# A change to a kernel

A Trainium2 kernel in raw Bass for eight cores. Each change is traced through the code before it is run; then its result is given, and at the end why.

## The inputs

From the reference program:

~~~python
D_MODEL = 1024
BATCH = 8
SEQ = 2048
DEPTH = 2
GRID_W = 64
CTX_LEN = 256
HEAD_DIM = 64
D_MIX = D_MODEL
A_WIDTH = D_MIX // 4
B_WIDTH = 3 * D_MIX // 8
C_WIDTH = D_MIX - A_WIDTH - B_WIDTH
A_BLOCKS = A_WIDTH // HEAD_DIM
B_HEADS = B_WIDTH // HEAD_DIM
C_HEADS = C_WIDTH // HEAD_DIM
CONV_W = 4
CONV_PAD_LEFT = 2
LRU_C = 8.0
GLA_RANK = 16
GLA_TAU = 16.0
CHUNK = 64
D_FF = 4 * D_MODEL
POS_BASE = 10000.0
EPS = 1e-6
SPLIT_SIZES = [A_WIDTH] * 2 + [B_WIDTH] * 4 + [GLA_RANK] + [C_WIDTH] * 4 + [C_HEADS] * 4
D_IN = sum(SPLIT_SIZES)
def setup_inputs(seed: int = 0) -> dict:
    key = jax.random.key(seed)
    ks = jax.random.split(key, 24)
    def nrm(k, shape, s):
        return s * jax.random.normal(k, shape, jnp.float32)
    x = nrm(ks[0], (BATCH, SEQ, D_MODEL), 1.0)
    c = nrm(ks[1], (BATCH, D_MODEL), 1.0)
    ctx = nrm(ks[2], (BATCH, CTX_LEN, D_MODEL), 1.0)
    c_ctx = nrm(ks[3], (D_MODEL,), 1.0)
    ada_w = nrm(ks[4], (DEPTH, D_MODEL, 6 * D_MODEL), D_MODEL ** -0.5)
    ada_b = nrm(ks[5], (DEPTH, 6 * D_MODEL), 0.01)
    norm1_g = 1.0 + nrm(ks[6], (DEPTH, D_MODEL), 0.02)
    norm2_g = 1.0 + nrm(ks[7], (DEPTH, D_MODEL), 0.02)
    w_in = nrm(ks[8], (DEPTH, D_MODEL, D_IN), D_MODEL ** -0.5)
    conv_w = nrm(ks[9], (DEPTH, CONV_W, A_WIDTH), CONV_W ** -0.5)
    conv_b = nrm(ks[10], (DEPTH, A_WIDTH), 0.01)
    lru_gate_w = nrm(ks[11], (DEPTH, 2, 2, A_BLOCKS, HEAD_DIM, HEAD_DIM), HEAD_DIM ** -0.5)
    lru_gate_b = nrm(ks[12], (DEPTH, 2, 2, A_WIDTH), 0.01)
    p = jax.random.uniform(ks[13], (DEPTH, 2, A_WIDTH), jnp.float32, 0.9, 0.999)
    lru_lambda = jnp.log(p) - jnp.log1p(-p)
    gla_w2 = nrm(ks[14], (DEPTH, 2, GLA_RANK, B_WIDTH), GLA_RANK ** -0.5)
    gla_b2 = 2.0 + nrm(ks[15], (DEPTH, 2, B_WIDTH), 0.1)
    i_bias = nrm(ks[16], (DEPTH, 2, C_HEADS), 0.1)
    f_bias = jnp.linspace(3.0, 6.0, C_HEADS, dtype=jnp.float32) + nrm(ks[17], (DEPTH, 2, C_HEADS), 0.1)
    mlstm_gate_b = jnp.stack([i_bias, f_bias], axis=2)
    head_norm_g = 1.0 + nrm(ks[18], (DEPTH, D_MIX), 0.02)
    w_out = nrm(ks[19], (DEPTH, D_MIX, D_MODEL), D_MIX ** -0.5)
    mlp_w1 = nrm(ks[20], (DEPTH, D_MODEL, D_FF), D_MODEL ** -0.5)
    mlp_w2 = nrm(ks[21], (DEPTH, D_FF, D_MODEL), D_FF ** -0.5)
    final_g = 1.0 + nrm(ks[22], (D_MODEL,), 0.02)
    return {"x": x, "c": c, "ctx": ctx, "c_ctx": c_ctx, "ada_w": ada_w, "ada_b": ada_b,
            "norm1_g": norm1_g, "norm2_g": norm2_g, "w_in": w_in, "conv_w": conv_w, "conv_b": conv_b,
            "lru_gate_w": lru_gate_w, "lru_gate_b": lru_gate_b, "lru_lambda": lru_lambda,
            "gla_w2": gla_w2, "gla_b2": gla_b2, "mlstm_gate_b": mlstm_gate_b, "head_norm_g": head_norm_g,
            "w_out": w_out, "mlp_w1": mlp_w1, "mlp_w2": mlp_w2, "final_g": final_g}
~~~

## The kernel

This version passes the check below. Parts that the changes do not touch are left out, as marked.

~~~python
import math
import numpy as np
import concourse.bass as bass
import concourse.mybir as mybir
from concourse.bass_utils import run_bass_kernel_spmd
F32 = mybir.dt.float32
BF16 = mybir.dt.bfloat16
I32 = mybir.dt.int32
AF = mybir.ActivationFunctionType
ALU = mybir.AluOpType
D = 1024
TL = 2048
TC = 256
T = TL + TC
# ... lines 15 to 35 left out
PC = {}
# ... lines 37 to 39 left out
    PC[_n] = (_o, _w)
# ... lines 41 to 98 left out
    def up(self, *key):
        self.n += 1
        self.counts[key] = self.n
        return self.sem, 1
# ... lines 103 to 106 left out
    def at(self, *key):
        return self.sem, (self.counts[key] if self.strict else self.counts.get(key, 0))
# ... lines 109 to 118 left out
CHUNKS = [(0, 256, 1)] + [(256 + 512 * i, 512, 0) for i in range(4)]
# ... lines 120 to 123 left out
NADA = 12
NU = 16
NR = 3
def ada_l(j):
    return j // NADA, j % NADA
def program(counts, strict):
# ... lines 130 to 143 left out
    at = [base]
    size = {F32: 4, BF16: 2, I32: 4}
    def tile(name, cols, dt=F32, off=None):
        if off is None:
            off = at[0]
            at[0] = off + (cols * size[dt] + 31) // 32 * 32
        assert off + cols * size[dt] <= nc.sbuf_usable_end, (name, off)
        return nc.alloc_sbuf_tensor_at(name, [128, cols], dt, offset=off)[:, :], off
    def v3(ap, b):
        return ap.rearrange('p (a b) -> p a b', b=b)
    def sig(name):
        return Sig(nc, name, counts, strict)
    IDf, _ = tile('IDf', 128)
    CB_, _ = tile('CB', 7 * 128, BF16); CB = v3(CB_, 128)
    IDb, MASKF, MASKB, ONESb, BLK64, EAb, EBb = [CB[:, i, :] for i in range(7)]
    MASKS = [MASKF, MASKB]
    PRM_, _ = tile('PRM', DEPTH * NPRM); PRM = v3(PRM_, NPRM)
    CCT, _ = tile('CCT', 16)
    CCb_, _ = tile('CCb', 16, BF16); CCb = v3(CCb_, 2)
    MOD_, _ = tile('MOD', DEPTH * 96); MOD = MOD_.rearrange('p (l a b) -> p l a b', l=DEPTH, b=2)
    A1_, _ = tile('A1', DEPTH * 16); A1 = A1_.rearrange('p (l a b) -> p l a b', l=DEPTH, b=2)
    A2_, _ = tile('A2', DEPTH * 16); A2 = A2_.rearrange('p (l a b) -> p l a b', l=DEPTH, b=2)
    EPSC, _ = tile('EPSC', 4)
    KAP_, _ = tile('KAP', DEPTH * 8); KAP = KAP_.rearrange('p (l a b) -> p l a b', l=DEPTH, b=2)
    NB_, _ = tile('NB', DEPTH * 18); NB = v3(NB_, 18)
    SS, _ = tile('SS', 4)
    SEL_, _ = tile('SEL', 12 * 128, BF16); SEL = v3(SEL_, 128)
    Wl_, _ = tile('Wl', 8 * 16, BF16); Wl = v3(Wl_, 16)
    W2_, _ = tile('W2', 768, BF16); W2 = W2_[0:16]
    BUF = [tile('BUF%d' % i, 8 * T, BF16) for i in range(2)]
    STREAM = [v3(b[0], T) for b in BUF]
    R = at[0]
    psum = nc.alloc_psum_tensor('psum', [128, 4096], F32)
    def ps(off, n, dt=F32, np_=128):
# ... lines 178 to 183 stand in the diff
    at[0] = R
    H2_, h2_off = tile('H2', 8 * 768, BF16); H2 = v3(H2_, 768)
    A1X, _ = tile('A1X', 8 * 768, BF16)
    RING = [tile('RING%d' % i, 4096, BF16)[0] for i in range(NR)]
    XT1_, _ = tile('XT1', 8 * 768)
    TM = [tile('TM%d' % i, 512)[0] for i in range(2)]
    TN = [tile('TN%d' % i, 512)[0] for i in range(2)]
    RS, _ = tile('RS', 768)
    XT0_, _ = tile('XT0', 8 * 768)
    XT = [v3(XT0_, 768), v3(XT1_, 768)]
# ... lines 194 to 196 left out
    LASTB = v3(tile('LASTB', 4 * T, F32, BUF[(DEPTH - 1 + 1) % 2][1])[0], T // 2)
# ... lines 198 to 202 left out
        return A1X[:, (f - 24) * 768 + o:(f - 24) * 768 + o + n]
    at[0] = h2_off
    Wx = [v3(tile('Wx%d' % i, 1024, BF16)[0], 128) for i in range(2)]
    Wga = [v3(tile('Wga%d' % i, 1024, BF16)[0], 128) for i in range(2)]
    GW_, _ = tile('GW', 1024, BF16); GW = v3(GW_, 128)
    W24_, _ = tile('W24', 8 * 120, BF16); W24 = v3(W24_, 120)
# ... lines 209 to 218 stand in the diff
    V1_, _ = tile('V1', NCH * 130, BF16); V1 = v3(V1_, 130)
    VA_, _ = tile('VA', T, BF16); VA = v3(VA_, 128)
    VB_, _ = tile('VB', T, BF16); VB = v3(VB_, 128)
    OUT, _ = tile('OUT', T); PL, _ = tile('PL', T)
    QDs = [tile('QD%d' % i, T, BF16)[0] for i in range(2)]
    KDs = [tile('KD%d' % i, T, BF16)[0] for i in range(2)]
    KTs = [v3(tile('KT0', T, BF16, qb_off)[0], 128), v3(tile('KT1', T, BF16, kb_off)[0], 128)]
# ... lines 226 to 235 left out
    at[0] = R + 12544
    XL_, _ = tile('XL', 8 * T); XL = v3(XL_, T)
    RSs = [tile('RSs%d' % i, 512)[0] for i in range(2)]
    TMPs = [tile('TMP%d' % i, 512)[0] for i in range(3)]
    CST, _ = tile('CST', NCST)
    PIDX = CST[:, 896:897]; RIDX = CST[:, 897:929]; CIDX = CST[:, 929:993]
    POSR_, _ = tile('POSR', 4 * 32); POSR = v3(POSR_, 32)
    POSC_, _ = tile('POSC', 4 * 64); POSC = v3(POSC_, 64)
    FRQ, _ = tile('FRQ', 2)
    PTI, _ = tile('PTI', 64, I32); PTF, _ = tile('PTF', 64); PTA = [tile('PTA%d' % i, 64)[0] for i in range(8)]
    assert at[0] <= wo_off + 4096
    at[0] = wo_off + 4096
    ST = [tile('ST%d' % i, D)[0] for i in range(3)]
    at[0] = BUF[1][1] + 2 * T * 2
    AW = [v3(tile('AW%d' % i, 4096, BF16)[0], 512) for i in range(3)]
    at[0] = BUF[1][1]
    MR = [tile('MR%d' % i, 512, F32, wo_off + i * 2048)[0] for i in range(2)]
    d_cst = sig('d_cst'); d_prm = sig('d_prm'); d_cc = sig('d_cc'); d_fg = sig('d_fg')
    d_st = [sig('d_st%d' % i) for i in range(3)]
    d_xs = sig('d_xs'); d_xt = [sig('d_xt%d' % i) for i in range(2)]; d_sp = [sig('d_sp%d' % i) for i in range(2)]
    d_aw = [sig('d_aw%d' % i) for i in range(3)]
    d_sel = sig('d_sel'); d_w2g = sig('d_w2g'); d_wl = sig('d_wl'); d_w24 = sig('d_w24'); d_gw = sig('d_gw')
    d_wx = [sig('d_wx%d' % i) for i in range(2)]; d_wga = [sig('d_wga%d' % i) for i in range(2)]
    d_wb = {(i, n): sig('d_wb%d%s' % (i, n)) for i in range(2) for n in 'qkvg'}
    d_wo = sig('d_wo'); d_bg = [sig('d_bg%d' % i) for i in range(DEPTH)]; d_ring = [sig('d_ring%d' % i) for i in range(NR)]
    d_out = [sig('d_out%d' % i) for i in range(2)]
    pe_x = sig('pe_x'); pe_ada = sig('pe_ada'); pe_norm = sig('pe_norm'); pe_lr = sig('pe_lr')
    pe_ga = sig('pe_ga'); pe_gp = sig('pe_gp'); pe_mlp = sig('pe_mlp'); pe_fin = sig('pe_fin')
    v_load = sig('v_load'); v_ada = sig('v_ada'); v_norm = sig('v_norm'); v_lr = sig('v_lr')
# ... lines 265 to 271 stand in the diff
        return a_ga if g < 2 else a_gp
    def grp_pe(g):
        return pe_ga if g < 2 else pe_gp
    def kind_of(g):
        return (g - 2) // 3
    def h_ready(l, c):
# ... lines 278 to 283 left out
    def sync_program(e):
        e.dma_start(out=CST, in_=cst_d).then_inc(*d_cst.landed())
        for l in range(DEPTH):
            e.dma_start(out=PRM[:, l, :], in_=prm_d[l]).then_inc(*d_prm.landed(l))
# ... lines 288 to 293 left out
        for c, (t0, n, _) in enumerate(CHUNKS):
# ... lines 295 to 315 left out
    def tensor_program(e):
        banks = Slots()
        def take(b, *freed):
            free(e, banks.swap(b, *freed))
        def chain(out, pairs):
            for i, (lhsT, rhs) in enumerate(pairs):
                inst = e.matmul(out, lhsT=lhsT, rhs=rhs, start=(i == 0), stop=(i == len(pairs) - 1))
            return inst
        e.wait_ge(*d_cst.at())
        e.wait_ge(*v_load.at('cb'))
        for it in range(NCH):
            e.wait_ge(*d_st[it % 3].at(it))
            for half in range(2):
                b = (it * 2 + half) % 4
                take(b, v_load, 'x', it, half)
                for q in range(4):
                    k = half * 4 + q
                    inst = e.transpose(ps(b * 512 + q * 128, 128), ST[it % 3][:, k * 128:(k + 1) * 128], IDf)
                inst.then_inc(*pe_x.up(it, half))
        e.wait_ge(*a_load.at('cc'))
        done = [0, 0]
# ... lines 337 to 354 stand in the diff
            pe, a = grp_pe(g), grp_a(g)
            e.wait_ge(*a.at('fsq', l, g))
            for c, (t0, n, _) in enumerate(CHUNKS):
                take(c % 4, a, 'fln', l, g, c)
                chain(ps(c % 4 * 512, n), [(BLK64, SQ[:, t0:t0 + n])]).then_inc(*pe.up('hn', l, g, c))
        ada(4)
        turn()
        for c, (t0, n, _) in enumerate(CHUNKS):
            e.wait_ge(*a_norm.at('sq', 0, c))
            take(c % 4, a_norm, 'ln', 0, c)
            chain(ps(c % 4 * 512, n), [(ONESb, STREAM[0][:, k, t0:t0 + n]) for k in range(8)]).then_inc(*pe_norm.up(0, c))
            ada(1)
        for l in range(DEPTH):
            HT = STREAM[l % 2]; Y = STREAM[(l + 1) % 2]
            def proj(W, M, c):
                t0, n, _ = CHUNKS[c]
                return [(W[:, k, 0:M], HT[:, k, t0:t0 + n]) for k in range(8)]
            e.wait_ge(*d_wl.at(l))
            for c, (t0, n, _) in enumerate(CHUNKS):
                e.wait_ge(*h_ready(l, c))
                take(c % 4, v_lr, 'lr', l, c)
                chain(ps(c % 4 * 512, n, np_=16), proj(Wl, 16, c)).then_inc(*pe_lr.up('lr', l, c))
            e.wait_ge(*d_w24.at(l))
            for c, (t0, n, _) in enumerate(CHUNKS):
                take((c + 1) % 4, v_lr, '24', l, c)
# ... lines 380 to 408 stand in the diff
                def nxt(*freed):
                    b = u[0] % 4
                    u[0] += 1
                    take(b, *freed)
                    return b * 512
                wb = WB[g % 2]
                e.wait_ge(*d_wb[g % 2, 'q'].at(l, g))
                for c, (t0, n, _) in enumerate(CHUNKS):
                    b = nxt(a_gp, 'q', l, g, c)
                    chain(ps(b, n), proj(wb['q'], 128, c)).then_inc(*pe_gp.up('q', l, g, c))
                e.wait_ge(*d_wb[g % 2, 'k'].at(l, g))
                for c, (t0, n, _) in enumerate(CHUNKS):
                    b = nxt(v_gp, 'k', l, g, c)
                    chain(ps(b, n), proj(wb['k'], 128, c)).then_inc(*pe_gp.up('k', l, g, c))
                e.wait_ge(*d_wb[g % 2, 'v'].at(l, g))
                for cb in range(0, NCH, 4):
                    b = nxt(v_gp, 'v1', l, g, cb)
                    for c in range(cb, min(cb + 4, NCH)):
                        inst = chain(ps(b + (c - cb) * 128, 128), [(HT[:, k, c * 128:(c + 1) * 128], wb['v'][:, k, :]) for k in range(8)])
                    inst.then_inc(*pe_gp.up('v', l, g, cb))
                for d in range(2):
                    if kd == 0:
                        if g == 2 and d == 0:
                            e.wait_ge(*d_w2g.at(l))
                        for c, (t0, n, _) in enumerate(CHUNKS):
                            b = nxt(a_gp, 'sp', l, g, d, c)
                            chain(ps(b, n), [(W2[:, d * 384 + (g - 2) * 128:d * 384 + (g - 1) * 128], LRT[:, t0:t0 + n])]).then_inc(*pe_gp.up('f', l, g, d, c))
                    else:
                        if l == 0 and g == 5 and d == 0:
                            e.wait_ge(*d_sel.at())
                        for c, (t0, n, _) in enumerate(CHUNKS):
                            b = nxt(a_gp, 'sp', l, g, d, c)
                            chain(ps(b, n), [(SEL[64:120, ((g - 5) * 2 + d) * 2 + 1, :], LRB[64:120, t0:t0 + n])]).then_inc(*pe_gp.up('f', l, g, d, c))
                        for c, (t0, n, _) in enumerate(CHUNKS):
                            b = nxt(v_gp, 'ig', l, g, d, c)
                            chain(ps(b, n), [(SEL[64:120, ((g - 5) * 2 + d) * 2, :], LRB[64:120, t0:t0 + n])]).then_inc(*pe_gp.up('i', l, g, d, c))
# ... lines 445 to 448 left out
                for d in range(2):
                    for cb in range(0, NCH, 4):
# ... lines 451 to 455 left out
                        for c in range(cb, min(cb + 4, NCH)):
                            inst = e.transpose(ps(b, 512, BF16)[:, (c - cb) * 128:(c - cb + 1) * 128], KDs[d][:, c * 128:(c + 1) * 128], IDb)
# ... lines 458 to 474 left out
                def outputs(d, i):
# ... lines 476 to 487 left out
                    s0, s1 = SCbs[d][:, i % 2, 0:128], SCbs[d][:, i % 2, 128:256]
                    inst = chain(ps(b * 512, 128), [(Sbs[d][:, i % 2, :], QDs[d][:, t]), (VA[:, c, :], s0), (VB[:, c, :], s1)])
                    if kd == 1:
                        if i > 0:
                            e.wait_ge(*g_gp.at('nsb', l, g, d, i - 1))
                        inst = chain(ps(b * 512 + 128, 128), [(nSbs[d][:, i % 2, :], QDs[d][:, t]), (EAb, s0), (EBb, s1)])
# ... lines 494 to 517 left out
            def after(p, f):
# ... lines 519 to 524 left out
                elif f % 5 == 2 and f // 5 < passes[p][1] // 128:
# ... lines 526 to 528 left out
                    for half in range(2):
                        b = 4 + j % 2 * 2 + half
                        take(b, a_fin if half else a_fin, 'sq', p, j)
                        for q in range(4):
                            inst = e.transpose(ps(b * 512 + q * 128, 128), XT[p % 2][:, half * 4 + q, j * 128:(j + 1) * 128], IDf)
# ... lines 534 to 538 left out
            for p, (p0, pn, subs) in enumerate(passes):
# ... lines 540 to 553 left out
                for q in range(4):
                    for f in range(32):
# ... lines 556 to 559 left out
                        for kt in range(2):
                            for s, (t0, n, _) in enumerate(subs):
# ... lines 562 to 566 left out
                                inst = e.matmul(ps(b * 512, n), lhsT=v3(RING[i % NR], 256)[:, f % 16, kt * 128:(kt + 1) * 128], rhs=a1t(l, f, t0 - p0, n),
# ... lines 568 to 579 left out
    def vector_program(e):
        def tt(out, in0, in1, op):
            return e.tensor_tensor(out=out, in0=in0, in1=in1, op=op)
        def ts(out, in0, s1, s2, op0, op1=None):
            if op1 is None:
                return e.tensor_scalar(out=out, in0=in0, scalar1=s1, scalar2=None, op0=op0)
            return e.tensor_scalar(out=out, in0=in0, scalar1=s1, scalar2=s2, op0=op0, op1=op1)
        def stt(out, in0, sc, in1, op0, op1):
            return e.scalar_tensor_tensor(out=out, in0=in0, scalar=sc, in1=in1, op0=op0, op1=op1)
        def scan(out, d0, d1, init):
            return e.tensor_tensor_scan(out=out, data0=d0, data1=d1, initial=init, op0=ALU.mult, op1=ALU.add)
# ... lines 591 to 600 left out
        for kk in range(8):
# ... lines 602 to 613 left out
            stt(ta, PTF[:, 0:n], -two_pi, ta, ALU.mult, ALU.add).then_inc(*v_load.up('a5', kk))
            e.wait_ge(*v_load.at('a5', kk))
            ts(ta, ta, 3.14159, -3.14159, ALU.min, ALU.max).then_inc(*v_load.up('ang', kk))
        for it in range(NCH):
            for half in range(2):
                e.wait_ge(*pe_x.at(it, half))
                pb = ps((it * 2 + half) % 4 * 512, 512)
                if it < 2:
                    e.tensor_copy(out=XL[:, half * 4:half * 4 + 4, it * 128:(it + 1) * 128], in_=v3(pb, 128)).then_inc(*v_load.up('x', it, half))
# ... lines 623 to 626 left out
                for q in range(4):
                    k = half * 4 + q
                    if k < 4:
                        pos = POSR[:, k, r0:r0 + 2].unsqueeze(2).broadcast_to([128, 2, 64])
                    else:
                        pos = POSC[:, k - 4, :].unsqueeze(1).broadcast_to([128, 2, 64])
                    inst = tt(v3(XL[:, k, it * 128:(it + 1) * 128], 64), v3(pb[:, q * 128:(q + 1) * 128], 64), pos, ALU.add)
                inst.then_inc(*v_load.up('x', it, half))
        def head_norm(l, g, OUT_, Y, RS_):
            v, a = grp_v(g), grp_a(g)
            for c, (t0, n, _) in enumerate(CHUNKS):
                r = RS_[c % 2][:, 0:n]
                e.wait_ge(*a.at('frs', l, g, c))
                tt(r, r, OUT_[:, t0:t0 + n], ALU.mult).then_inc(*v.up('fr', l, g, c))
                e.wait_ge(*v.at('fr', l, g, c))
                if g >= 2:
                    e.wait_ge(*a.at('g', l, g, c))
                stt(Y[:, g, t0:t0 + n], r, prm(l, 'hng', g), Y[:, g, t0:t0 + n], ALU.mult, ALU.mult).then_inc(*v.up('y', l, g, c))
        done = [0, 0]
        def ada(n, flush=False):
            for _ in range(n):
                j = done[0]
# ... lines 649 to 655 stand in the diff
        def turned():
            j = done[1]
# ... lines 658 to 664 stand in the diff
            o, _ = PC[nm]
            ts(AA[:, l], MOD[:, l, wh * 8:wh * 8 + 8, :], 1.0, None, ALU.add).then_inc(*v_ada.up(nm, l))
            e.wait_ge(*v_ada.at(nm, l))
            tt(AA[:, l], AA[:, l], PRM[:, l, o:o + 8].unsqueeze(2).broadcast_to([128, 8, 2]), ALU.mult).then_inc(*v_ada.up(nm + 's', l))
        for l in range(DEPTH):
            e.wait_ge(*d_prm.at(l))
            o, _ = PC['b2']
            ts(NB[:, l, 0:6], PRM[:, l, o:o + 6], -1.0, None, ALU.mult)
            o, _ = PC['mgf']
            ts(NB[:, l, 6:12], PRM[:, l, o:o + 6], -1.0, None, ALU.mult)
            e.wait_ge(*a_ada.at('kap', l))
            ts(KAP[:, l, :, 1], KAP[:, l, :, 0], -16.0, None, ALU.mult).then_inc(*v_ada.up('kap2', l))
            e.wait_ge(*v_ada.at('kap2', l))
            ts(KAP[:, l, :, 0], KAP[:, l, :, 0], -8.0, None, ALU.mult).then_inc(*v_ada.up('der', l))
        ada(4)
        turned()
        e.wait_ge(*v_ada.at('mod', 3))
        scales(0, A1, 'n1g', 1)
        e.wait_ge(*v_ada.at('n1gs', 0))
        for c, (t0, n, s_) in enumerate(CHUNKS):
            e.wait_ge(*a_norm.at('rs', 0, c))
            for k in range(8):
# ... lines 687 to 690 left out
                stt(TMPs[k % 3][:, 0:n], XL[:, k, t0:t0 + n], A1[:, 0, k, s_:s_ + 1], RSs[c % 2][:, 0:n], ALU.mult, ALU.mult).then_inc(*v_norm.up(0, c, k))
            ada(1)
        tn = Slots()
        tnn = 0
        for l in range(DEPTH):
            HT = STREAM[l % 2]; Y = STREAM[(l + 1) % 2]
# ... lines 697 to 704 left out
            for c, (t0, n, _) in enumerate(CHUNKS):
                e.wait_ge(*pe_lr.at('lr', l, c))
                e.tensor_copy(out=LRT[:, t0:t0 + n], in_=ps(c % 4 * 512, n, np_=16)).then_inc(*v_lr.up('lr', l, c))
            e.memset(LRB[64:128, :], 0.0).then_inc(*v_lr.up('z', l))
            for c, (t0, n, _) in enumerate(CHUNKS):
                e.wait_ge(*a_lr.at('24', l, c))
                pb = ps((c + 1) % 4 * 512, n)
# ... lines 712 to 764 stand in the diff
                scales(1, A1, 'n1g', 1)
                scales(1, A2, 'n2g', 4)
            for g in range(2, GROUPS):
                kd = kind_of(g)
                u = [5]
                def nxt():
# ... lines 771 to 773 left out
                for c, (t0, n, _) in enumerate(CHUNKS):
# ... lines 775 to 783 left out
                for d in range(2):
                    u[0] += 5
                    for c in range(NCH):
# ... lines 787 to 790 left out
                        scan(plc, ONESb, plc, 0.0).then_inc(*v_gp.up('sc', l, g, d, c))
                    for c, (t0, n, _) in enumerate(CHUNKS):
                        r = (c * 2 if kd == 0 else c) + 5
                        e.wait_ge(*a_gp.at('eq', l, g, d, c))
                        tt(QDs[d][:, t0:t0 + n], T1bs[(r + d) % 2][:, 0:n], Qb[:, t0:t0 + n], ALU.mult).then_inc(*v_gp.up('qd', l, g, d, c))
                        if kd == 0:
                            e.wait_ge(*a_gp.at('ek', l, g, d, c))
                            tt(KDs[d][:, t0:t0 + n], T1bs[(r + 1 + d) % 2][:, 0:n], Kb[:, t0:t0 + n], ALU.mult).then_inc(*v_gp.up('kd', l, g, d, c))
# ... lines 799 to 815 left out
                for d in range(2):
                    if kd == 1:
                        e.memset(nSbs[d], 0.0)
                    inst = e.memset(Sbs[d], 0.0)
# ... lines 820 to 849 left out
                def add(d, i):
# ... lines 851 to 923 left out
            for p, (p0, pn, subs) in enumerate(passes):
# ... lines 925 to 932 left out
                for q in range(4):
                    for kt in range(2):
                        k = 2 * q + kt
                        for s, (t0, n, s_) in enumerate(subs):
                            x = XT[p % 2][:, k, t0 - p0:t0 - p0 + n]
                            e.wait_ge(*pe_mlp.at('o', l, p, k, s))
                            stt(x, ps((4 + kt * 2 + s) * 512, n), MOD[:, l, 40 + k, s_:s_ + 1], x, ALU.mult, ALU.add).then_inc(*v_mlp.up('x', l, p, k, s))
# ... lines 940 to 946 left out
    def scalar_program(e):
        def act(out, in_, func, bias=None, scale=None):
            kw = {}
            if bias is not None:
                kw['bias'] = bias
            if scale is not None:
                kw['scale'] = scale
            return e.activation(out=out, in_=in_, func=func, **kw)
        e.wait_ge(*d_cc.at())
        act(CCb, v3(CCT, 2), AF.Silu).then_inc(*a_load.up('cc'))
        e.wait_ge(*v_load.at('frq', 1))
        act(FRQ, FRQ, AF.Exp, scale=-math.log(10000.0) / 256.0).then_inc(*a_load.up('frq'))
# ... lines 959 to 962 left out
        for l in range(DEPTH):
            e.wait_ge(*d_prm.at(l))
            o, _ = PC['lam']
            act(KAP[:, l, :, 0], PRM[:, l, o:o + 4], AF.Exp, scale=-1.0).then_inc(*a_ada.up('kap0', l))
            e.wait_ge(*a_ada.at('kap0', l))
            e.wait_ge(*v_load.at('eps'))
            act(KAP[:, l, :, 0], KAP[:, l, :, 0], AF.Ln, bias=EPSC[:, 1:2]).then_inc(*a_ada.up('kap', l))
        def head_norm(l, g, OUT_, SQ, RS_):
            a, v, pe = grp_a(g), grp_v(g), grp_pe(g)
            act(SQ, OUT_, AF.Square).then_inc(*a.up('fsq', l, g))
            for c, (t0, n, _) in enumerate(CHUNKS):
# ... lines 974 to 979 stand in the diff
        for c, (t0, n, s_) in enumerate(CHUNKS):
            e.wait_ge(*v_load.at('x', (t0 + n) // 128 - 1, 1))
            for k in range(8):
                inst = act(STREAM[0][:, k, t0:t0 + n], XL[:, k, t0:t0 + n], AF.Square)
            inst.then_inc(*a_norm.up('sq', 0, c))
# ... lines 985 to 988 left out
            act(rs, ps(c % 4 * 512, n), AF.Ln, bias=EPSC[:, 0:1], scale=1.0 / D).then_inc(*a_norm.up('ln', 0, c))
            e.wait_ge(*a_norm.at('ln', 0, c))
            act(rs, rs, AF.Exp, scale=-0.5).then_inc(*a_norm.up('rs', 0, c))
            for k in range(8):
                e.wait_ge(*v_norm.at(0, c, k))
                act(STREAM[0][:, k, t0:t0 + n], TMPs[k % 3][:, 0:n], AF.Identity, bias=MOD[:, 0, k, s_:s_ + 1]).then_inc(*a_norm.up('h', 0, c, k))
        tnn = 0
        rsu = None
        for l in range(DEPTH):
            HT = STREAM[l % 2]; Y = STREAM[(l + 1) % 2]
            e.wait_ge(*d_xs.at(4))
            e.wait_ge(*v_lr.at('z', l))
            for c, (t0, n, _) in enumerate(CHUNKS):
                pb = ps((c + 1) % 4 * 512, n)
# ... lines 1003 to 1050 stand in the diff
                u = [0]
                def nxt():
                    b = u[0] % 4
                    u[0] += 1
                    return b * 512
                e.wait_ge(*grp_v(g - 1).at('y', l, g - 1, 4))
                for c, (t0, n, _) in enumerate(CHUNKS):
                    e.wait_ge(*pe_gp.at('q', l, g, c))
                    act(Qb[:, t0:t0 + n], ps(nxt(), n), AF.Copy, scale=0.125).then_inc(*a_gp.up('q', l, g, c))
                u[0] += 10
                t1n = 0
                for d in range(2):
                    nb = NB[:, l, kd * 6 + (g - 2) % 3 * 2 + d:kd * 6 + (g - 2) % 3 * 2 + d + 1]
                    for c, (t0, n, _) in enumerate(CHUNKS):
# ... lines 1065 to 1068 left out
                        elif d == 1:
                            e.wait_ge(*v_gp.at('kd', l, g, 0, 4))
                        act(t, ps(nxt(), n), AF.Exp, bias=nb, scale=-1.0).then_inc(*a_gp.up('sp', l, g, d, c))
# ... lines 1072 to 1074 left out
                        act(PL[:, t0:t0 + n], t, AF.Ln, bias=EPSC[:, 1:2]).then_inc(*a_gp.up('pl', l, g, d, c))
                    e.wait_ge(*v_gp.at('sc', l, g, d, NCH - 1))
                    Pv = v3(PL, 128)
                    act(DECs[d], Pv[:, :, 127] if d == 0 else Pv[:, :, 0], AF.Exp, scale=-sc_).then_inc(*a_gp.up('dec', l, g, d))
                    for c, (t0, n, _) in enumerate(CHUNKS):
# ... lines 1080 to 1086 left out
                        act(T1bs[(r + d) % 2][:, 0:n], PL[:, t0:t0 + n], AF.Exp, scale=-sc_).then_inc(*a_gp.up('eq', l, g, d, c))
# ... lines 1088 to 1135 left out
            def squares(key, p, s, ks):
                t0, n, _ = passes[p][2][s]
                o = t0 - passes[p][0]
                for k in ks:
                    e.wait_ge(*v_mlp.at('xo' if key == '2' else 'x', l, p, k, s))
                    dst = H2[:, k, o:o + n] if key == '2' else Y[:, k, t0:t0 + n]
                    inst = act(dst, XT[p % 2][:, k, o:o + n], AF.Square)
# ... lines 1143 to 1156 left out
            def shifted(key, p, s, k):
# ... lines 1158 to 1161 left out
                sh = MOD[:, l, 24 + k, s_:s_ + 1] if key == '2' else MOD[:, l + 1, k, s_:s_ + 1]
# ... lines 1163 to 1243 left out
    def gpsimd_program(e):
# ... lines 1245 to 1249 left out
        def lru(l):
            e.dma_start(out=W24, in_=cols(wg24_d[l], 0, 120)).then_inc(*d_w24.landed(l))
            for a in range(2):
                e.dma_start(out=Wx[a], in_=cols(win_d[l], a * 128)).then_inc(*d_wx[a].landed(l))
                e.dma_start(out=Wga[a], in_=cols(win_d[l], 256 + a * 128)).then_inc(*d_wga[a].landed(l))
            e.dma_start(out=GW_, in_=gatew_d[l]).then_inc(*d_gw.landed(l))
# ... lines 1256 to 1267 left out
        def ada(js):
            for j in js:
                l, i = ada_l(j)
                if j >= 3:
                    e.wait_ge(*pe_ada.at('mm', j - 3))
                e.dma_start(out=AW[j % 3], in_=cols(adaw_d[l], i * 512, 512)).then_inc(*d_aw[j % 3].landed(j))
        ada(range(3))
        e.dma_start(out=SEL_, in_=sel_d).then_inc(*d_sel.landed())
        small(0)
        ada(range(3, 6))
        lru(0)
        ada(range(6, 12))
        e.wait_ge(*a_norm.at('h', 0, 4, 7))
# ... lines 1281 to 1291 stand in the diff
                lru(l)
# ... lines 1293 to 1298 stand in the diff
                kd = kind_of(g)
                mlp_weights(l, range(2 * g, 2 * g + 2))
                e.wait_ge(*grp_v(g - 1).at('y', l, g - 1, 4))
                e.wait_ge(*v_gp.at('v1', l, g, 16))
                e.tensor_copy(out=VA[:, :, 0:64], in_=V1[:, :, 0:64])
                e.tensor_copy(out=VB[:, :, 64:128], in_=V1[:, :, 64:128]).then_inc(*g_gp.up('vb', l, g))
                e.memset(OUT, 0.0).then_inc(*g_gp.up('oz', l, g))
# ... lines 1306 to 1308 left out
                def sb(d, i):
# ... lines 1310 to 1314 left out
                    e.tensor_tensor(out=Sbs[d][:, (i + 1) % 2, :], in0=SbFs[d][:, (i + 1) % 2, 0:128], in1=BLK64, op=ALU.mult).then_inc(*g_gp.up('sb', l, g, d, i))
                def nsb(d, i):
# ... lines 1317 to 1322 left out
                    e.tensor_scalar(out=nSbs[d][:, (i + 1) % 2, :], in0=BLK64, scalar1=Rsts[d][:, 128:129], scalar2=DECs[d][:, c:c + 1],
                                    op0=ALU.mult, op1=ALU.mult).then_inc(*g_gp.up('nsb', l, g, d, i))
                def add(d, i):
# ... lines 1326 to 1328 left out
                    if d == 1:
                        e.wait_ge(*g_gp.at('oa', l, g, 0, i))
                    elif i > 0:
                        e.wait_ge(*g_gp.at('oa', l, g, 1, i - 1))
                    else:
                        e.wait_ge(*g_gp.at('oz', l, g))
                    e.tensor_tensor(out=OUT[:, t], in0=OUT[:, t], in1=T2s[d][:, i % 2, :], op=ALU.add).then_inc(*g_gp.up('oa', l, g, d, i))
# ... lines 1336 to 1394 left out
~~~

## The check

Each version is built for the chip and then run in the instruction-level simulator with its race detector on. The run must end, and the outputs must be finite and agree with the reference within bounds. A version can fail by a data race, a semaphore race, a deadlock, NaN or inf, wrong values, a read of memory that it has not written, or a refusal by the build. The simulator fills memory that was never written with NaN and refuses most reads of bytes that still belong to an earlier tile.

## Change 1, to the kernel above

~~~diff
--- before.py
+++ after.py
@@ -178,6 +178,7 @@
         if dt == F32:
             return psum[0:np_, off:off + n]
         return psum[0:np_, off:off + (n + 1) // 2].bitcast(dt)[:, 0:n]
+    XP = psum[:, 256:256 + T]
     def prm(l, name, i=0):
         o, _ = PC[name]
         return PRM[:, l, o + i:o + i + 1]
@@ -209,10 +210,17 @@
     LRB, _ = tile('LRB', T, BF16); LRT = LRB[0:16]
     WB = [{n: v3(tile('WB%d%s' % (i, n), 1024, BF16)[0], 128) for n in 'qkvg'} for i in range(2)]
     GRP = at[0]
-    XA, _ = tile('XA', T); XCv, _ = tile('XCv', T); XCb, _ = tile('XCb', T, BF16)
-    AB, ab_off = tile('AB', T); BBf, _ = tile('BBf', T); H, _ = tile('H', T)
-    SQA, _ = tile('SQA', T, BF16, ab_off)
-    T1a, _ = tile('T1a', 512); T2a, _ = tile('T2a', 512); T1c, _ = tile('T1c', 512)
+    XC = []; XCb = []; Ha = []; SQA = []
+    for a in range(2):
+        t, off = tile('XC%d' % a, T); XC.append(t)
+        Ha.append(tile('Ha%d' % a, T, F32, off)[0])
+        t, off = tile('XCb%d' % a, T, BF16); XCb.append(t)
+        SQA.append(tile('SQA%d' % a, T, BF16, off)[0])
+    RA = [tile('RA%d' % d, T)[0] for d in range(2)]
+    IM = [tile('IM%d' % d, T)[0] for d in range(2)]
+    E2 = [tile('E2%d' % i, 512)[0] for i in range(2)]
+    TIo = [tile('TI%d' % i, 512) for i in range(2)]
+    TI = [t[0] for t in TIo]; RSA = [tile('RSA%d' % i, 512, F32, TIo[i][1])[0] for i in range(2)]
     assert at[0] <= MIXEND
     at[0] = GRP
     Qb, qb_off = tile('Qb', T, BF16); Kb, kb_off = tile('Kb', T, BF16)
@@ -265,7 +273,7 @@
     v_ga = sig('v_ga'); v_gp = sig('v_gp'); v_mlp = sig('v_mlp'); v_fin = sig('v_fin')
     a_load = sig('a_load'); a_ada = sig('a_ada'); a_norm = sig('a_norm'); a_lr = sig('a_lr')
     a_ga = sig('a_ga'); a_gp = sig('a_gp'); a_mlp = sig('a_mlp'); a_fin = sig('a_fin')
-    g_gp = sig('g_gp')
+    g_ga = sig('g_ga'); g_gp = sig('g_gp')
     def grp_v(g):
         return v_ga if g < 2 else v_gp
     def grp_a(g):
@@ -337,18 +345,18 @@
         def ada(n, flush=False):
             for _ in range(n):
                 j = done[0]
-                take(4, v_ada, 'row', j)
+                take(6, v_ada, 'row', j)
                 e.wait_ge(*d_aw[j % 3].at(j))
-                chain(ps(4 * 512, 512, np_=2), [(CCb[:, k, :], AW[j % 3][:, k, :]) for k in range(8)]).then_inc(*pe_ada.up('mm', j))
+                chain(ps(6 * 512, 512, np_=2), [(CCb[:, k, :], AW[j % 3][:, k, :]) for k in range(8)]).then_inc(*pe_ada.up('mm', j))
                 done[0] += 1
                 while done[1] < done[0] - (0 if flush else 1):
                     turn()
         def turn():
             j = done[1]
-            take(5, v_ada, 'mod', j)
+            take(7, v_ada, 'mod', j)
             e.wait_ge(*v_ada.at('row', j))
             for q in range(4):
-                inst = e.transpose(ps(5 * 512 + q * 2, 2), MR[j % 2][0:2, q * 128:(q + 1) * 128], IDf[0:2, 0:2])
+                inst = e.transpose(ps(7 * 512 + q * 2, 2), MR[j % 2][0:2, q * 128:(q + 1) * 128], IDf[0:2, 0:2])
             inst.then_inc(*pe_ada.up('tr', j))
             done[1] += 1
         def head_norm(l, g, SQ):
@@ -380,29 +388,39 @@
                 chain(ps((c + 1) % 4 * 512, n, np_=120), proj(W24, 120, c)).then_inc(*pe_lr.up('24', l, c))
             if l == 0:
                 ada(1)
-            for a in range(2):
+            def lru_in(a):
                 e.wait_ge(*d_wx[a].at(l))
                 for c, (t0, n, _) in enumerate(CHUNKS):
-                    take(c % 4, v_ga, 'xa', l, a, c)
-                    chain(ps(c % 4 * 512, n), proj(Wx[a], 128, c)).then_inc(*pe_ga.up('x', l, a, c))
+                    take(c, v_ga, 'cv', l, a, 4, 3)
+                    chain(XP[:, t0:t0 + n], proj(Wx[a], 128, c)).then_inc(*pe_ga.up('x', l, a, c))
+            def lru_gate_branch(a):
                 e.wait_ge(*d_wga[a].at(l))
                 for c, (t0, n, _) in enumerate(CHUNKS):
-                    b = (c + 1) % 4
-                    take(b, v_ga, 'g', l, a, c)
-                    chain(ps(b * 512, n), proj(Wga[a], 128, c)).then_inc(*pe_ga.up('g', l, a, c))
-                if l == 0:
-                    ada(2)
-                e.wait_ge(*a_ga.at('xcb', l, a))
-                e.wait_ge(*d_gw.at(l))
-                for d in range(2):
-                    for c, (t0, n, _) in enumerate(CHUNKS):
+                    take(5, a_ga, 'ge', l, a, c)
+                    chain(ps(5 * 512, n), proj(Wga[a], 128, c)).then_inc(*pe_ga.up('g', l, a, c))
+            def lru_gates(a, blocks):
+                for c, (t0, n, _) in enumerate(CHUNKS):
+                    e.wait_ge(*g_ga.at('xcb', l, a, c))
+                    for d in range(2):
                         for w in range(2):
-                            b = (d * 10 + c * 2 + w) % 4
-                            take(b, a_ga, 'sr' if w == 0 else 'si', l, a, d, c)
-                            chain(ps(b * 512, n), [(GW[:, a * 4 + d * 2 + w, :], XCb[:, t0:t0 + n])]).then_inc(*pe_ga.up('r' if w == 0 else 'i', l, a, d, c))
-                        if l == 0 and c in (1, 3) or l == 0 and d == 1 and c == 4:
-                            ada(1, a == 1 and d == 1 and c == 4)
-                head_norm(l, a, SQA)
+                            b = d * 2 + w
+                            take(b, a_ga, 'sr' if w == 0 else 'si', l, a, c, d)
+                            chain(ps(b * 512, n), [(GW[:, a * 4 + d * 2 + w, :], XCb[a][:, t0:t0 + n])]).then_inc(*pe_ga.up('r' if w == 0 else 'i', l, a, c, d))
+                    if l == 0:
+                        ada(blocks[c], a == 1 and c == 4)
+            lru_in(0)
+            lru_gate_branch(0)
+            lru_gate_branch(1)
+            if l == 0:
+                ada(4)
+            e.wait_ge(*d_gw.at(l))
+            lru_gates(0, [0, 1, 0, 1, 0])
+            lru_in(1)
+            if l == 0:
+                ada(3)
+            lru_gates(1, [1, 1, 1, 1, 1])
+            head_norm(l, 0, SQA[0])
+            head_norm(l, 1, SQA[1])
             for g in range(2, GROUPS):
                 kd = kind_of(g)
                 u = [0]
@@ -649,7 +667,7 @@
                 e.wait_ge(*pe_ada.at('mm', j))
                 if j >= 2:
                     e.wait_ge(*pe_ada.at('tr', j - 2))
-                e.tensor_copy(out=MR[j % 2][0:2, :], in_=ps(4 * 512, 512, np_=2)).then_inc(*v_ada.up('row', j))
+                e.tensor_copy(out=MR[j % 2][0:2, :], in_=ps(6 * 512, 512, np_=2)).then_inc(*v_ada.up('row', j))
                 done[0] += 1
                 while done[1] < done[0] - (0 if flush else 1):
                     turned()
@@ -658,7 +676,7 @@
             l, i = ada_l(j)
             o, _ = PC['adab']
             e.wait_ge(*pe_ada.at('tr', j))
-            tt(MOD[:, l, 4 * i:4 * i + 4, :], v3(ps(5 * 512, 8), 2), PRM[:, l, o + 4 * i:o + 4 * i + 4].unsqueeze(2).broadcast_to([128, 4, 2]),
+            tt(MOD[:, l, 4 * i:4 * i + 4, :], v3(ps(7 * 512, 8), 2), PRM[:, l, o + 4 * i:o + 4 * i + 4].unsqueeze(2).broadcast_to([128, 4, 2]),
                ALU.add).then_inc(*v_ada.up('mod', j))
             done[1] += 1
         def scales(l, AA, nm, wh):
@@ -712,53 +730,45 @@
                 tt(LRB[96:120, t0:t0 + n], pb[96:120, :], LRB[96:120, t0:t0 + n], ALU.subtract).then_inc(*v_lr.up('24', l, c))
             if l == 0:
                 ada(1)
-            for a in range(2):
+            def conv(a):
+                o, _ = PC['convw']
+                e.wait_ge(*a_ga.at('id', l, a, 4))
                 for c, (t0, n, _) in enumerate(CHUNKS):
-                    e.wait_ge(*pe_ga.at('x', l, a, c))
-                    e.tensor_copy(out=XA[:, t0:t0 + n], in_=ps(c % 4 * 512, n)).then_inc(*v_ga.up('xa', l, a, c))
-                for c, (t0, n, _) in enumerate(CHUNKS):
-                    pb = ps((c + 1) % 4 * 512, n)
-                    t = (T2a, T1c)[c % 2][:, 0:n]
-                    e.wait_ge(*a_ga.at('sq', l, a, c))
-                    ts(t, t, 0.044715, 1.0, ALU.mult, ALU.add).then_inc(*v_ga.up('u1', l, a, c))
-                    e.wait_ge(*v_ga.at('u1', l, a, c))
-                    tt(t, t, pb, ALU.mult).then_inc(*v_ga.up('u2', l, a, c))
-                    e.wait_ge(*a_ga.at('sg', l, a, c))
-                    tt(Y[:, a, t0:t0 + n], t, pb, ALU.mult).then_inc(*v_ga.up('g', l, a, c))
-                if l == 0:
-                    ada(2)
-                o, _ = PC['convw']
-                for seg, (s0, n) in enumerate(((0, TC), (TC, TL))):
-                    e.wait_ge(*a_ga.at('cv', l, a, seg))
+                    lo, hi = (0, TC) if c == 0 else (TC, T)
                     for j, sh in ((0, -2), (1, -1), (3, 1)):
+                        u0, u1 = max(t0, lo - sh), min(t0 + n, hi - sh)
                         if j:
-                            e.wait_ge(*v_ga.at('cv', l, a, seg, j - 1 if j == 1 else 1))
-                        lo, hi = max(0, -sh), n - max(0, sh)
-                        stt(XCv[:, s0 + lo:s0 + hi], XA[:, s0 + lo + sh:s0 + hi + sh], PRM[:, l, o + a * 4 + j:o + a * 4 + j + 1],
-                            XCv[:, s0 + lo:s0 + hi], ALU.mult, ALU.add).then_inc(*v_ga.up('cv', l, a, seg, j))
+                            e.wait_ge(*v_ga.at('cv', l, a, c, 0 if j == 1 else 1))
+                        stt(XC[a][:, u0:u1], XP[:, u0 + sh:u1 + sh], PRM[:, l, o + a * 4 + j:o + a * 4 + j + 1], XC[a][:, u0:u1],
+                            ALU.mult, ALU.add).then_inc(*v_ga.up('cv', l, a, c, j))
+            def recur(a):
                 for d in range(2):
                     for c, (t0, n, _) in enumerate(CHUNKS):
-                        t = (T1a, T1c)[c % 2][:, 0:n]
-                        if d == 1 and c == 0:
-                            e.wait_ge(*v_ga.at('scan', l, a, 0))
-                        e.wait_ge(*a_ga.at('si', l, a, d, c))
-                        tt(t, t, T2a[:, 0:n], ALU.mult).then_inc(*v_ga.up('m', l, a, d, c))
-                        e.wait_ge(*v_ga.at('m', l, a, d, c))
-                        tt(BBf[:, t0:t0 + n], t, XCv[:, t0:t0 + n], ALU.mult).then_inc(*v_ga.up('b', l, a, d, c))
-                        if l == 0 and c in (1, 3):
-                            ada(1)
+                        e.wait_ge(*a_ga.at('rt', l, a, d, c))
+                        e.wait_ge(*g_ga.at('im', l, a, c, d))
+                        tt(IM[d][:, t0:t0 + n], E2[(d * 5 + c) % 2][:, 0:n], IM[d][:, t0:t0 + n], ALU.mult).then_inc(*v_ga.up('b', l, a, d, c))
                     e.wait_ge(*v_ga.at('b', l, a, d, 4))
                     if d == 0:
-                        scan(H, AB, BBf, 0.0).then_inc(*v_ga.up('scan', l, a, 0))
+                        scan(IM[0], RA[0], IM[0], 0.0).then_inc(*v_ga.up('scan', l, a, 0))
                     else:
-                        scan(XA[:, 0:TC][:, ::-1], AB[:, 0:TC][:, ::-1], BBf[:, 0:TC][:, ::-1], 0.0).then_inc(*v_ga.up('scanc', l, a))
+                        scan(IM[1][:, 0:TC][:, ::-1], RA[1][:, 0:TC][:, ::-1], IM[1][:, 0:TC][:, ::-1], 0.0).then_inc(*v_ga.up('scanc', l, a))
                         e.wait_ge(*v_ga.at('scanc', l, a))
-                        scan(XA[:, TC:T][:, ::-1], AB[:, TC:T][:, ::-1], BBf[:, TC:T][:, ::-1], XA[:, 0:1]).then_inc(*v_ga.up('scan', l, a, 1))
+                        scan(IM[1][:, TC:T][:, ::-1], RA[1][:, TC:T][:, ::-1], IM[1][:, TC:T][:, ::-1], IM[1][:, 0:1]).then_inc(*v_ga.up('scan', l, a, 1))
                 e.wait_ge(*v_ga.at('scan', l, a, 1))
-                tt(H, H, XA, ALU.add).then_inc(*v_ga.up('h', l, a))
-                if l == 0:
-                    ada(1, a == 1)
-                head_norm(l, a, H, Y, (T1a, T1c))
+                tt(Ha[a], IM[0], IM[1], ALU.add).then_inc(*v_ga.up('h', l, a))
+            conv(0)
+            if l == 0:
+                ada(4)
+                ada(2)
+            conv(1)
+            if l == 0:
+                ada(3)
+            recur(0)
+            if l == 0:
+                ada(5, True)
+            head_norm(l, 0, Ha[0], Y, RSA)
+            recur(1)
+            head_norm(l, 1, Ha[1], Y, RSA)
             if l == 0:
                 e.wait_ge(*v_ada.at('mod', 2 * NADA - 1))
                 scales(0, A2, 'n2g', 4)
@@ -974,6 +984,8 @@
                 e.wait_ge(*pe.at('hn', l, g, c))
                 if c >= 2:
                     e.wait_ge(*v.at('y', l, g, c - 2))
+                elif g == 1:
+                    e.wait_ge(*v.at('y', l, 0, 3 + c))
                 act(RS_[c % 2][:, 0:n], ps(c % 4 * 512, n), AF.Ln, bias=EPSC[:, 0:1], scale=1.0 / 64).then_inc(*a.up('fln', l, g, c))
                 e.wait_ge(*a.at('fln', l, g, c))
                 act(RS_[c % 2][:, 0:n], RS_[c % 2][:, 0:n], AF.Exp, scale=-0.5).then_inc(*a.up('frs', l, g, c))
@@ -1003,48 +1015,57 @@
                 e.wait_ge(*pe_lr.at('24', l, c))
                 act(LRB[64:88, t0:t0 + n], pb[64:88, :], AF.Copy)
                 act(LRB[96:120, t0:t0 + n], pb[96:120, :], AF.Copy).then_inc(*a_lr.up('24', l, c))
-            for a in range(2):
+            def conv_middle(a):
+                o, _ = PC['convw']
                 for c, (t0, n, _) in enumerate(CHUNKS):
-                    t = (T2a, T1c)[c % 2][:, 0:n]
+                    e.wait_ge(*pe_ga.at('x', l, a, c))
+                    act(XC[a][:, t0:t0 + n], XP[:, t0:t0 + n], AF.Identity, bias=prm(l, 'convb', a),
+                        scale=PRM[:, l, o + a * 4 + 2:o + a * 4 + 3]).then_inc(*a_ga.up('id', l, a, c))
+            def gelu(a):
+                for c, (t0, n, _) in enumerate(CHUNKS):
                     e.wait_ge(*pe_ga.at('g', l, a, c))
-                    if c >= 2:
-                        e.wait_ge(*v_ga.at('g', l, a, c - 2))
-                    act(t, ps((c + 1) % 4 * 512, n), AF.Square).then_inc(*a_ga.up('sq', l, a, c))
-                    e.wait_ge(*v_ga.at('u2', l, a, c))
-                    act(t, t, AF.Sigmoid, scale=2.0 * math.sqrt(2.0 / math.pi)).then_inc(*a_ga.up('sg', l, a, c))
-                e.wait_ge(*v_ga.at('xa', l, a, 4))
-                o, _ = PC['convw']
-                for seg, (s0, n) in enumerate(((0, TC), (TC, TL))):
-                    act(XCv[:, s0:s0 + n], XA[:, s0:s0 + n], AF.Identity, bias=prm(l, 'convb', a),
-                        scale=PRM[:, l, o + a * 4 + 2:o + a * 4 + 3]).then_inc(*a_ga.up('cv', l, a, seg))
-                e.wait_ge(*v_ga.at('cv', l, a, 1, 3))
-                act(XCb, XCv, AF.Copy).then_inc(*a_ga.up('xcb', l, a))
-                for d in range(2):
-                    kap, kap2 = KAP[:, l, a * 2 + d, 0:1], KAP[:, l, a * 2 + d, 1:2]
-                    for c, (t0, n, _) in enumerate(CHUNKS):
-                        t = (T1a, T1c)[c % 2][:, 0:n]
-                        e.wait_ge(*pe_ga.at('r', l, a, d, c))
-                        if c >= 2:
-                            e.wait_ge(*v_ga.at('b', l, a, d, c - 2))
-                        elif d == 1:
-                            e.wait_ge(*v_ga.at('scan', l, a, 0))
-                        elif c == 1:
-                            e.wait_ge(*v_ga.at('g', l, a, 4))
-                        act(t, ps((d * 10 + c * 2) % 4 * 512, n), AF.Sigmoid, bias=prm(l, 'lgb', a * 4 + d * 2)).then_inc(*a_ga.up('sr', l, a, d, c))
-                        e.wait_ge(*a_ga.at('sr', l, a, d, c))
-                        act(AB[:, t0:t0 + n], t, AF.Exp, scale=kap).then_inc(*a_ga.up('ab', l, a, d, c))
-                        e.wait_ge(*a_ga.at('ab', l, a, d, c))
-                        act(t, t, AF.Exp, scale=kap2).then_inc(*a_ga.up('a2', l, a, d, c))
-                        e.wait_ge(*a_ga.at('a2', l, a, d, c))
-                        act(t, t, AF.Sqrt, bias=EPSC[:, 1:2], scale=-1.0)
-                        e.wait_ge(*pe_ga.at('i', l, a, d, c))
+                    act(Y[:, a, t0:t0 + n], ps(5 * 512, n), AF.Gelu_apprx_tanh).then_inc(*a_ga.up('ge', l, a, c))
+            def sigmoids(a):
+                for c, (t0, n, _) in enumerate(CHUNKS):
+                    for d in range(2):
+                        e.wait_ge(*pe_ga.at('r', l, a, c, d))
+                        if a == 1 and c == 0:
+                            e.wait_ge(*v_ga.at('scan', l, 0, d))
+                        act(RA[d][:, t0:t0 + n], ps(d * 2 * 512, n), AF.Sigmoid, bias=prm(l, 'lgb', a * 4 + d * 2)).then_inc(*a_ga.up('sr', l, a, c, d))
+                        e.wait_ge(*pe_ga.at('i', l, a, c, d))
                         if c >= 1:
-                            e.wait_ge(*v_ga.at('m', l, a, d, c - 1))
-                        elif d == 0:
-                            e.wait_ge(*v_ga.at('g', l, a, 4))
-                        act(T2a[:, 0:n], ps((d * 10 + c * 2 + 1) % 4 * 512, n), AF.Sigmoid, bias=prm(l, 'lgb', a * 4 + d * 2 + 1)).then_inc(*a_ga.up('si', l, a, d, c))
-                e.wait_ge(*v_ga.at('h', l, a))
-                head_norm(l, a, H, SQA, (T1a, T1c))
+                            e.wait_ge(*g_ga.at('im', l, a, c - 1, d))
+                        act(TI[d][:, 0:n], ps((d * 2 + 1) * 512, n), AF.Sigmoid, bias=prm(l, 'lgb', a * 4 + d * 2 + 1)).then_inc(*a_ga.up('si', l, a, c, d))
+            def roots(a):
+                def root(i):
+                    d, c = i // 5, i % 5
+                    n = CHUNKS[c][1]
+                    t = E2[i % 2][:, 0:n]
+                    e.wait_ge(*g_ga.at('e2', l, a, d, c))
+                    act(t, t, AF.Ln, bias=EPSC[:, 1:2], scale=-1.0).then_inc(*a_ga.up('l1', l, a, d, c))
+                    e.wait_ge(*a_ga.at('l1', l, a, d, c))
+                    act(t, t, AF.Exp, scale=0.5).then_inc(*a_ga.up('rt', l, a, d, c))
+                for i in range(10):
+                    d, c = i // 5, i % 5
+                    t0, n, _ = CHUNKS[c]
+                    e.wait_ge(*a_ga.at('sr', l, a, c, d))
+                    act(RA[d][:, t0:t0 + n], RA[d][:, t0:t0 + n], AF.Exp, scale=KAP[:, l, a * 2 + d, 0:1]).then_inc(*a_ga.up('ab', l, a, d, c))
+                    if i >= 1:
+                        root(i - 1)
+                root(9)
+            conv_middle(0)
+            gelu(0)
+            gelu(1)
+            sigmoids(0)
+            conv_middle(1)
+            roots(0)
+            sigmoids(1)
+            e.wait_ge(*v_ga.at('h', l, 0))
+            e.wait_ge(*g_ga.at('im', l, 1, 4, 1))
+            head_norm(l, 0, Ha[0], SQA[0], RSA)
+            roots(1)
+            e.wait_ge(*v_ga.at('h', l, 1))
+            head_norm(l, 1, Ha[1], SQA[1], RSA)
             for g in range(2, GROUPS):
                 kd = kind_of(g)
                 sc_ = 1.0 / 16.0 if kd == 0 else 1.0
@@ -1281,11 +1302,29 @@
         e.wait_ge(*d_xs.at(4))
         group_weights(0, 2)
         group_weights(0, 3)
-        ada(range(12, 2 * NADA))
+        def lru_cast(l, a):
+            for c, (t0, n, _) in enumerate(CHUNKS):
+                e.wait_ge(*v_ga.at('cv', l, a, c, 3))
+                e.tensor_copy(out=XCb[a][:, t0:t0 + n], in_=XC[a][:, t0:t0 + n]).then_inc(*g_ga.up('xcb', l, a, c))
+        def lru_inputs(l, a):
+            for c, (t0, n, _) in enumerate(CHUNKS):
+                for d in range(2):
+                    e.wait_ge(*a_ga.at('si', l, a, c, d))
+                    if a == 1 and c == 0:
+                        e.wait_ge(*v_ga.at('h', l, 0))
+                    e.tensor_tensor(out=IM[d][:, t0:t0 + n], in0=TI[d][:, 0:n], in1=XC[a][:, t0:t0 + n], op=ALU.mult).then_inc(*g_ga.up('im', l, a, c, d))
+        def lru_squares(l, a):
+            for i in range(10):
+                d, c = i // 5, i % 5
+                t0, n, _ = CHUNKS[c]
+                e.wait_ge(*a_ga.at('ab', l, a, d, c))
+                if i >= 2:
+                    e.wait_ge(*v_ga.at('b', l, a, (i - 2) // 5, (i - 2) % 5))
+                elif a == 1:
+                    e.wait_ge(*v_ga.at('b', l, 0, 1, 4))
+                e.tensor_tensor(out=E2[i % 2][:, 0:n], in0=RA[d][:, t0:t0 + n], in1=RA[d][:, t0:t0 + n], op=ALU.mult).then_inc(*g_ga.up('e2', l, a, d, c))
         for l in range(DEPTH):
-            if l == 0:
-                e.wait_ge(*v_ada.at('mod', 2 * NADA - 1))
-            else:
+            if l > 0:
                 e.wait_ge(*pe_gp.at('hn', l - 1, GROUPS - 1, 4))
                 small(l)
                 e.wait_ge(*pe_mlp.at('w1', l - 1, 2, 31, 1))
@@ -1293,6 +1332,22 @@
                 e.wait_ge(*pe_mlp.at('o', l - 1, 2, 7, 1))
                 group_weights(l, 2)
                 group_weights(l, 3)
+            lru_cast(l, 0)
+            if l == 0:
+                ada(range(12, 17))
+            lru_inputs(l, 0)
+            if l == 0:
+                ada(range(17, 19))
+            lru_cast(l, 1)
+            if l == 0:
+                ada(range(19, 22))
+            lru_squares(l, 0)
+            lru_inputs(l, 1)
+            if l == 0:
+                ada(range(22, 24))
+            lru_squares(l, 1)
+            if l == 0:
+                e.wait_ge(*v_ada.at('mod', 2 * NADA - 1))
             e.dma_start(out=WO, in_=wout_d[l].rearrange('(g p) c -> p g c', p=128)).then_inc(*d_wo.landed(l))
             mlp_weights(l, range(4))
             for g in range(2, GROUPS):
~~~

### Trace

**1. Hunks in order.**
- `XP = psum[:, 256:256 + T]`: columns 256 to 2559, banks 0 to 4.
- Group-A tiles: `XC`/`Ha` share bytes, `XCb`/`SQA` share bytes, `TI`/`RSA` share bytes; `RA`, `IM` and `E2` are new.
- New signal `g_ga`.
- PE `ada`/`turn`: banks 4, 5 become 6, 7.
- PE group A is split into `lru_in`, `lru_gate_branch` and `lru_gates`, with a new spread of `ada` calls.
- DVE `ada`: the same bank move. DVE group A becomes `conv` and `recur`, with a new `ada` spread.
- ACT `head_norm`: an extra wait for g == 1. ACT group A becomes `conv_middle`, `gelu`, `sigmoids` and `roots`.
- GpSimd: takes the cast, the input product and the square, and its `ada(range(12, 24))` is cut into four pieces between them.

**2. XP geometry.** Chunk 0 is `XP[:, 0:256]`, psum 256 to 511, bank 0. Chunk 1 is psum 512 to 1023, bank 1. Chunk 4 starts at t0 = 1792, psum 2048, bank 4. Each matmul stays within one bank, so `take(c, ...)` names the right one.

**3. Conv edges.** Chunk 0, j = 0, sh = -2: u0 = 2, u1 = 256, reading 0 to 253. Chunk 1: u0 = 258, reading from 256. Chunk 4, j = 3, sh = 1: u1 = 2303, reading up to 2303. Could a shifted read reach a bank still being written? `e.wait_ge(*a_ga.at('id', l, a, 4))` comes after every `x` matmul, and PE takes banks 0 to 4 again only on `'cv', l, a, 4, 3`. Meanwhile PE uses banks 5 to 7 and ACT's gelu reads bank 5. `stt` has one PSUM input and SBUF for the other, within the PSUM page's limit of one. Values and order hold.

**4. Shared bytes.** `TI[d]` rewritten at a = 1, c = 0: ACT has just waited `scan l,0,d`, which follows `b` of chunk 4, which waited `im(0,4,d)`. `RA[d]` is covered by that same wait. `IM` is rewritten by GpSimd after `h l,0`. `E2[i % 2]` is rewritten after `b(i-2)`. `RSA` over `TI`: ACT waits `im l,1,4,1` before `head_norm(0)`. `Ha[0]` over `XC[0]`: the sum follows both scans, hence every `im(0, ...)`. `SQA[0]` over `XCb[0]`: `h` implies every `si` and `ab`, hence every gate matmul. These are ordered.

**5. Count of ada blocks.** PE: `ada(4)` gives j = 0..3, five `ada(1)` give 4..8, and the one after the `'24'` loop gives 9. New code: `ada(4)` gives 10..13; `lru_gates(0, [0, 1, 0, 1, 0])` gives 14 after chunk 1 and 15 after chunk 3; `ada(3)` gives 16..18; `lru_gates(1, [1, 1, 1, 1, 1])` gives 19, 20, 21, 22, 23 after chunks 0 to 4. The total is 24. The old spread confirms the ten before group A: 10 + 2 × 7 = 24. DVE: 10, then 4 + 2, 3 and 5, again 24.

**6. DVE's `ada(5, True)` flushes every row; PE flushes only the last.** Does DVE block on `tr 19` while PE is ahead? PE's `mm 20` needs `row 19`, already issued by DVE, and then `turn` does 19. The pattern repeats to 22, and j = 23 is flushed on both. That difference alone makes no cycle.

**7. Early AW loads against PE.** GpSimd issues 12..16 after `lru_cast(0)`, waiting for `mm` 9..13. PE needs aw 12 and 13 in `ada(4)`; the cast depends only on `conv(0)`, which DVE does before its own `ada(4)`. Loads 17 and 18 come after `lru_inputs(0)`. That needs all gates(0) matmuls, and between those PE runs only mm 14 and 15, already loaded. PE then reaches mm 17 after gates(0). Loads 19..21 follow `lru_cast(1)` and wait for mm 16..18, which precede gates(1). All of these proceed.

**8. The last piece: who loads aw 22?** GpSimd's order is `lru_cast(l, 1)`, `ada(range(19, 22))`, `lru_squares(l, 0)`, `lru_inputs(l, 1)`, then `ada(range(22, 24))`. Before load 22, `lru_inputs(0, 1)` must run c = 0..4, each with `e.wait_ge(*a_ga.at('si', l, a, c, d))`. Its last trips wait for `si(0,1,4,0)` and `si(0,1,4,1)`.
- ACT raises those after `e.wait_ge(*pe_ga.at('i', l, a, c, d))` with c = 4.
- PE reaches the chunk-4 gate matmuls only after chunk 3 ends with `ada(blocks[3])` = `ada(1)`, j = 22.
- That call does `e.wait_ge(*d_aw[j % 3].at(j))`, i.e. `d_aw[1]` for load 22.
- Load 22 is issued only by `ada(range(22, 24))`, behind the waits above.

The cycle is: PE waits for load 22; GpSimd, which issues it, waits for `si` of chunk 4; ACT waits for PE's chunk-4 `i`.

**9. Can anything break the cycle?** Trips at c = 0, 1, 2 pass, as loads 19, 20, 21 exist. At c = 3 the gates are issued, `si(0,1,3,*)` and `im(0,1,3,*)` complete, then PE stops. PE takes its stream in order: the tensor-engine page lets only LDWEIGHTS move ahead, with matmuls in program order, and chunk 4 is also behind an explicit wait. The earlier `ada` pieces end at 21, and `d_aw` has no other printed increment. DVE is in `ada(5, True)`: it has taken row 21 and waits for `mm 22` or `tr 21`, so it also stops.

**10. Could the wait pass on an old value?** Slot 1 was loaded for j = 1, 4, ..., 19; load 22 is its eighth. `at(22)` names the count of that load, so the seven earlier completions do not reach it. The class's `landed` body is left out, but a wait keyed to load 22 is the stated use.

**11. Other places, briefly.** `WO` now waits on `mod` 23 later than before but still ahead of its DMA, so MR's bytes are guarded. New tiles total 72704 bytes against 56832; `MIXEND` is in left-out lines, so that total cannot be formed. GpSimd's new operands are all in SBUF. At layer 1 no `ada` runs, so the cycle exists only in layer 0.

**12. Weighing.** Steps 2 to 7 leave nothing ahead of step 8. The cycle there does not depend on timing: load 22 is queued behind work that needs the matmuls queued behind load 22. The forecast is a hang in layer 0, with PE stopped after chunk 3 of the second block's gates.

Verdict before the run: it deadlocks (chance of passing: 3 in 100).

### Result

The version deadlocked.

~~~text
DeadlockException: Deadlock detected!
simulate(): machine quiescent with 5 timeline(s) still parked — deadlock:
  Core 0: PE waits for PL, PL waits for ACT, ACT waits for PE.
  Core 0: PE is stuck at I-1124 (EventSemaphore, just before kernel.py:330): d_aw1 (Sem113) is 112 and must be >= 128. PL I-35784 (DMACopy, kernel.py:1294) would add 16, but comes 5 instructions after I-35779, where PL is stuck.
  Core 0: PL is stuck at I-35779 (EventSemaphore, just before kernel.py:1315): a_ga (Sem160) is 86 and must be >= 88. ACT I-29478 (Activation, kernel.py:964) would add 1, but comes 1 instruction after I-29477, where ACT is stuck; 197 more instructions would add to it.
  Core 0: ACT is stuck at I-29477 (EventSemaphore, just before kernel.py:964): pe_ga (Sem144) is 56 and must be >= 57. PE I-1141 (Matmult, kernel.py:330) would add 1, but comes 17 instructions after I-1124, where PE is stuck; 83 more instructions would add to it.
  Core 0: SP is stuck at I-38046 (EventSemaphore, just before kernel.py:316): v_gp (Sem153) is 0 and must be >= 1278. DVE I-20594 (TensorCopy, kernel.py:786) would add 1, but comes 101 instructions after I-20493, where DVE is stuck; 2555 more instructions would add to it.
  Core 0: DVE is stuck at I-20493 (EventSemaphore, just before kernel.py:600): pe_ada (Sem141) is 43 and must be >= 45. PE I-1132 (Matmult, kernel.py:330) would add 1, but comes 8 instructions after I-1124, where PE is stuck; 4 more instructions would add to it.
~~~

## Trying a fix

Step 8 found this. `d_aw1` at 112 lacks load 22 (128), `a_ga` 88 is `si` of d = 0, chunk 4, and `pe_ga` 57 is that chunk's first `r`. `mm` 22 must follow all chunk-4 gates; the PE spread alone places it, leaving load order intact.

~~~diff
--- before.py
+++ after.py
@@ -419,5 +419,5 @@
             if l == 0:
                 ada(3)
-            lru_gates(1, [1, 1, 1, 1, 1])
+            lru_gates(1, [1, 1, 1, 0, 2])
             head_norm(l, 0, SQA[0])
             head_norm(l, 1, SQA[1])
~~~

The five blocks remain 19 to 23, but 22 and 23 now follow every gate matmul, so GpSimd can finish `lru_inputs(0, 1)` and issue both loads. The flushing `ada(2, True)` alternates with DVE: `row` 22 needs `tr` 21, which PE issues after `mm` 22. Head norms follow on both engines. The remaining risk is a race or wrong value in the new group-A code that the hang kept from running, as layer 1 and left-out lines were never reached. Chance of passing: 84 in 100.

The patched version passed the check.

The run confirms that the hang is gone and shows no second fault; the patched version was not run on a chip. It cures the fault, giving up the placement of block 22 among the gates. "`mm` 22 must follow all chunk-4 gates" holds only for the printed Pool order: moving `ada(range(22, 24))` before `lru_inputs(l, 1)` is another place. "left-out lines were never reached" is false: the failing run passed the left-out start-up lines.

## Why change 1 failed

The deciding rule comes from the code: each engine's stream stops at its own unmet wait, so a load queued behind a wait is not issued until that wait is met. Before the change, Pool's `ada(range(12, 2 * NADA))` had no gate work between its loads. A chip would hang too (not run): the Trainium skill's hang page lists an unsatisfiable set of semaphore waits as a cause.

The trace in hindsight. Step 8 decided it, and steps 9 and 10 closed the escapes: loads 19 to 21 carry chunks 0 to 2, and the seven earlier loads of slot 1 fall short of load 22's count.

One detail in step 8 is false: "ACT waits for PE's chunk-4 `i`". The value awaited is 57, which is `r` of chunk 4, d = 0; the `i` wait comes after it. The cycle stays the same.

Step 9 left DVE's wait open between `mm` 22 and `tr` 21; 45 is `tr` 21. Step 10 leaned on the left-out body of `landed`, and 112 against 128 settles it. Step 11 could not compare its 72704 bytes with the room below `MIXEND`; the run began, so the build accepted the layout.

Step 6's finding that DVE's full flush makes no cycle with PE fits the patched version, which keeps DVE's `ada(5, True)` and passed.

To carry over. When one queue's loads are cut into pieces between compute work, list for each load the waits ahead of it on that queue, and check that none needs work which the consuming engine issues only after using that load.
